# A change to a kernel

A Trainium2 kernel in Tile for eight cores. Each change is traced through the code before it is run; then its result is given, and at the end why.

## The inputs

From the reference program:

~~~python
D_MODEL = 1024
BATCH = 1
SEQ = 1024
DEPTH = 1
CHUNK = 64
Q_BLOCK = 128
PLE_DIM = 256
GLA_HEADS = 4
GLA_DK = D_MODEL // 8
GLA_DV = D_MODEL // 4
GLA_LOWRANK = 16
GLA_TAU = 16.0
SB_HEADS = 8
SB_DH = D_MODEL // 8
GLA_QK = GLA_HEADS * GLA_DK
GLA_V = GLA_HEADS * GLA_DV
SB_W = SB_HEADS * SB_DH
EPS = 1e-6
kernel_name = "hybrid_gla_stickbreak_gated_block"
_drawn_inputs = setup_float32
def setup_float32(seed: int = 0) -> dict:
    key = jax.random.key(0)
    ks = jax.random.split(key, 16)
    d_in = _d_in()
    f32 = jnp.float32
    def nrm(k, shape, fan_in):
        return jax.random.normal(k, shape, f32) * (fan_in ** -0.5)
    def gain(k, shape):
        return 1.0 + 0.05 * jax.random.normal(k, shape, f32)
    return {
        "x": jax.random.normal(ks[0], (BATCH, SEQ, D_MODEL), f32),
        "p": jax.random.normal(ks[1], (DEPTH, BATCH, SEQ, PLE_DIM), f32),
        "g_mix": gain(ks[2], (DEPTH, D_MODEL)),
        "w_in": nrm(ks[3], (DEPTH, D_MODEL, d_in), D_MODEL),
        "w_alpha": nrm(ks[4], (DEPTH, GLA_LOWRANK, GLA_QK), GLA_LOWRANK),
        "b_alpha": 0.5 + 0.1 * jax.random.normal(ks[5], (DEPTH, GLA_QK), f32),
        "g_gla_out": gain(ks[6], (DEPTH, GLA_HEADS, GLA_DV)),
        "w_out_gla": nrm(ks[7], (DEPTH, GLA_V, D_MODEL), GLA_V),
        "w_out_sb": nrm(ks[8], (DEPTH, SB_W, D_MODEL), SB_W),
        "w_out": nrm(ks[9], (DEPTH, D_MODEL, D_MODEL), D_MODEL),
        "g_ple": gain(ks[10], (DEPTH, D_MODEL)),
        "w_ple_gate": nrm(ks[11], (DEPTH, D_MODEL, D_MODEL), D_MODEL),
        "w_ple": nrm(ks[12], (DEPTH, PLE_DIM, D_MODEL), PLE_DIM),
        "g_final": gain(ks[13], (D_MODEL,)),
    }
def setup_float32(seed=0):
    import zlib
    import numpy as np
    out = dict(_drawn_inputs(seed))
    spreads = {}
    factors = {'b_alpha': 4.586, 'g_gla_out': 3.976, 'g_ple': 20.903}
    for name, (base, spread) in spreads.items():
        noise = np.random.default_rng([zlib.crc32(name.encode()), seed]).standard_normal(out[name].shape)
        drawn = base * np.exp(spread * noise) if base else spread * noise
        out[name] = __import__('jax').numpy.asarray(drawn.astype(out[name].dtype))
    for name, factor in factors.items():
        out[name] = (out[name] * factor).astype(out[name].dtype)
    return out
def setup_inputs():
    return {k: jnp.asarray(v).astype(jnp.bfloat16) for k, v in setup_float32(0).items()}
~~~

## The kernel

This version passes the check below. Parts that the changes do not touch are left out, as marked.

~~~python
import numpy as np
import concourse.bass as bass
import concourse.tile as tile
from concourse import libnrt, mybir
from concourse.masks import make_identity
from concourse.kernels.custom_comms.mesh import (
    tile_mesh_allgather_device,
    tile_mesh_alltoall_device,
)
BF = mybir.dt.bfloat16
F16 = mybir.dt.float16
F32 = mybir.dt.float32
ACTF = mybir.ActivationFunctionType
# ... lines 14 to 16 left out
OFF_QA, OFF_KA, OFF_VA, OFF_LR, OFF_GA = 0, 512, 1024, 2048, 2064
# ... lines 18 to 25 left out
def kernel(tc, ins, outs):
# ... lines 27 to 34 left out
    vpid = nc.vector.partition_id()
    from contextlib import ExitStack
    with ExitStack() as st:
        cp = st.enter_context(tc.sbuf_pool(name="const", bufs=1))
        wp = st.enter_context(tc.sbuf_pool(name="wts", bufs=1))
        big = st.enter_context(tc.sbuf_pool(name="big", bufs=1))
        KB = 1024
        RX, RM, RH, RW, RT = 0, 16 * KB, 48 * KB, 64 * KB, 86 * KB
        RB = 94 * KB
        sp = st.enter_context(tc.sbuf_pool(name="sp", bufs=1))
        sb = st.enter_context(tc.sbuf_pool(name="sb", bufs=3))
        pacc = st.enter_context(tc.psum_pool(name="pacc", bufs=3))
        pz = st.enter_context(tc.psum_pool(name="pz", bufs=4))
        po = st.enter_context(tc.psum_pool(name="po", bufs=1))
# ... lines 49 to 80 left out
        wva = big.tile([128, 8, 272], BF, name="wva", offset=wnext[0])
# ... lines 82 to 84 left out
        wal = wp.tile([16, 128], BF, name="wal")
        nc.sync.dma_start(out=wal[:], in_=ins["w_alpha"][0])
        wka = wload(OFF_KA + head * 128, 128, "wka")
        wqa = wload(OFF_QA + head * 128, 128, "wqa")
        x_own = sp.tile([128, 1024], BF, name="x_own")
        p_own = sp.tile([128, 256], BF, name="p_own")
# ... lines 91 to 94 left out
        flag = cp.tile([128, 1], F32, name="flag")
        nc.sync.dma_start(out=flag[:], in_=flag_t[bass.ds(pid, 1), :].rearrange("o p -> p o"))
        wm = big.tile([128, 8, 2048], BF, name="wm", offset=RM)
# ... lines 98 to 105 left out
        wpl = wfull("w_ple", "wpl", 2)
# ... lines 107 to 109 left out
        ident = cp.tile([128, 128], BF, name="ident")
# ... lines 111 to 116 left out
        def rows_to_cols(rows, n, name):
            pt = pz.tile([128, 8, 128], BF, name="pt", tag="z")
# ... lines 119 to 123 left out
        def after(inst, *prev):
            for q in prev:
                tc.add_manual_dep(inst.ins, q.ins.name, NOSYNC, reason="activation table order")
            return inst
        silu_insts, sp_insts, exp_insts, pre = [], [], [], []
        def act_sp(**kw):
            sp_insts.append(after(nc.scalar.activation(func=ACTF.Softplus, **kw), pre[0]))
        def act_el(**kw):
            i = after(nc.scalar.activation(**kw), pre[1])
            exp_insts.append(i)
            return i
        hTo = sp.tile([128, 8, 128], BF, name="hTo")
# ... lines 136 to 138 left out
        def tr_tile(i):
            pt = pz.tile([128, 8, 128], BF, name="pt", tag="z")
# ... lines 141 to 164 left out
            ps = po.tile([128, 512], F32, name="oT")
# ... lines 166 to 171 left out
        def projT(w, col, m, src, lo, n=512, z=False):
            ps = pz.tile([128, 512], F32, name="z", tag="z") if z else pacc.tile([128, 512], F32, name="acc")
            for k in range(8):
                nc.tensor.matmul(ps[:m, :n], lhsT=w[:, k, col:col + m], rhs=src[:, k, lo:lo + n],
                                 start=(k == 0), stop=(k == 7))
            return ps
        xoff = [RX]
        def xtmp(name):
            t = big.tile([128, 512], F32, name=name, offset=xoff[0])
            xoff[0] += 2 * KB
            return t
        def silu_from(ps, rsb, name):
            g = xtmp(name + "_g")
            nc.vector.tensor_tensor(out=g[:], in0=ps, in1=rsb, op=ALU.mult)
            r = sp.tile([128, 512], BF, name=name)
            silu_insts.append(nc.scalar.activation(out=r[:], in_=g[:], func=ACTF.Silu))
            return r
        scale = 128.0 ** -0.5
        sgb, sga = [], []
        qTb = sp.tile([128, 1024], BF, name="qTb")
        kTb = sp.tile([128, 1024], BF, name="kTb")
        def sb_gate(hf, ps):
            sgb.append(silu_from(ps[:], rsB[:, hf * 512:(hf + 1) * 512], f"sgb{hf}"))
        def sb_k(hf, ps):
            sl = slice(hf * 512, (hf + 1) * 512)
            nc.vector.tensor_tensor(out=kTb[:, sl], in0=ps[:], in1=rsB[:, sl], op=ALU.mult)
        def sb_q(hf, ps):
            sl = slice(hf * 512, (hf + 1) * 512)
            nc.vector.scalar_tensor_tensor(out=qTb[:, sl], in0=ps[:], scalar=scale, in1=rsB[:, sl], op0=ALU.mult, op1=ALU.mult)
        ntri = cp.tile([128, 128], F16, name="ntri")
        nc.gpsimd.memset(ntri[:], -1.0)
        nc.gpsimd.affine_select(out=ntri[:], in_=ntri[:], compare_op=ALU.is_gt, fill=0.0, base=0,
                                pattern=[[-1, 128]], channel_multiplier=1)
        nones = cp.tile([128, 128], F16, name="nones")
        nc.gpsimd.memset(nones[:], -1.0)
        m01 = cp.tile([128, 128], F16, name="m01")
        nc.gpsimd.memset(m01[:], 1.0)
        nc.gpsimd.affine_select(out=m01[:], in_=m01[:], compare_op=ALU.is_gt, fill=0.0, base=0,
                                pattern=[[1, 128]], channel_multiplier=-1)
        mpast = cp.tile([128, 4, 128], mybir.dt.int8, name="mpast")
        mfut = cp.tile([128, 4, 128], mybir.dt.int8, name="mfut")
        tm = sb.tile([128, 4, 128], BF, name="tm", tag="q2", bufs=2)
        nc.gpsimd.memset(tm[:], 1.0)
        nc.gpsimd.affine_select(out=tm[:], in_=tm[:], compare_op=ALU.is_ge, fill=0.0, base=0,
                                pattern=[[0, 4], [1, 128]], channel_multiplier=-1)
        nc.gpsimd.memset(tm[0:64, :, 64:128], 0.0)
        nc.gpsimd.tensor_copy(out=mpast[:], in_=tm[:])
        tm2 = sb.tile([128, 4, 128], BF, name="tm2", tag="q2", bufs=2)
        nc.gpsimd.memset(tm2[:], 1.0)
        nc.gpsimd.affine_select(out=tm2[:], in_=tm2[:], compare_op=ALU.is_gt, fill=0.0, base=0,
                                pattern=[[0, 4], [-1, 128]], channel_multiplier=1)
        nc.gpsimd.memset(tm2[64:128, :, 0:64], 0.0)
        nc.gpsimd.tensor_copy(out=mfut[:], in_=tm2[:])
        rmask = cp.tile([128, 8, 64], BF, name="rmask")
        nc.gpsimd.memset(rmask[:], 1.0)
        nc.gpsimd.memset(rmask[:, :, 0:1], 0.0)
        epsb = cp.tile([128, 1], F32, name="epsb")
        nc.gpsimd.memset(epsb[:], EPS)
        warm = big.tile([128, 512], BF, name="warm", offset=RB)
        nc.vector.memset(warm[:], 0.0)
        def warm_up(n):
            ps = po.tile([128, 512], F32, name="oT")
            for _ in range(n):
                nc.tensor.matmul(ps[:], lhsT=warm[:, 0:128], rhs=warm[:], start=True, stop=True)
        hTh = big.tile([128, 8, 512], BF, name="hTh", offset=RT)
        rsBh = sp.tile([128, 512], F32, name="rsBh")
        rsnh = cp.tile([128, 4], F32, name="rsnh")
        st_all = sp.tile([128, 8, 256], BF, name="st_all")
        rso = cp.tile([128, 128], F32, name="rso")
        h2 = lambda n: bass.ds((vpid % 2) * n, n)
        with tc.manual_schedule(engines={mybir.EngineType.PE, mybir.EngineType.Activation, mybir.EngineType.DVE, mybir.EngineType.Pool}):
            warm_up(5)
            gm = rows_to_cols(pm, 8, "gm")
            sumsq_tile(0)
            for i in range(4):
                pt = tr_tile(i)
                nc.vector.tensor_copy(out=hT[:, :, i * 128:(i + 1) * 128], in_=pt[:])
            gain_hT(0)
            sumsq_tile(1)
            sumsq_tile(2)
            sumsq_tile(3)
            warm_up(4)
            ps_g = projT(wgb, 0, 128, hT, 0)
            ps_k = projT(wkb, 0, 128, hT, 0)
            dg = rs_diag(0)
            ps_q = projT(wqb, 0, 128, hT, 0)
            rs_row(0, dg, scalar=True)
            gain_hT(1)
            sumsq_tile(4)
            sumsq_tile(5)
            sumsq_tile(6)
            sumsq_tile(7)
            sb_gate(0, ps_g)
            sb_k(0, ps_k)
            sb_q(0, ps_q)
            ps_g = projT(wgb, 0, 128, hT, 512, z=True)
            ps_k = projT(wkb, 0, 128, hT, 512, z=True)
            nc.vector.tensor_copy(out=hTh[:], in_=hT[:, :, h2(512)])
            nc.vector.tensor_copy(out=hTo[:].rearrange("p k (a t) -> p k a t", a=2),
                                  in_=hT[:].rearrange("p k (a t) -> p k a t", a=2)[:, :, :, bass.ds(vpid * 64, 64)])
            dg = rs_diag(1)
            ps_q = projT(wqb, 0, 128, hT, 512, z=True)
            ps_ga = [projT(wga, 0, 128, hTh, 0, z=True)]
            nc.gpsimd.memset(st_all[:, 0, 0:1], 0.0)
            rs_row(1, dg, scalar=False)
            ps_ga.append(projT(wga, 128, 128, hTh, 0))
            sb_gate(1, ps_g)
            sb_k(1, ps_k)
            nc.vector.tensor_copy(out=rsBh[:], in_=rsB[:, h2(512)])
            nc.vector.tensor_copy(out=rsnh[:], in_=rsn[:, h2(4)])
            sb_q(1, ps_q)
            nc.vector.tensor_copy(out=rso[:].rearrange("p (a t) -> p a t", a=2),
                                  in_=rsB[:].rearrange("p (a t) -> p a t", a=2)[:, :, bass.ds(vpid * 64, 64)])
            for b in range(2):
                sga.append(silu_from(ps_ga[b][:], rsBh[:], f"sga{b}"))
            pcol = rows_to_cols(prow, 11, "pcol")
# ... lines 288 to 295 stand in the diff
                    nc.tensor.matmul(ps[:, bb * 128:(bb + 1) * 128], lhsT=hT[:, k, b * 128:(b + 1) * 128],
# ... lines 297 to 506 stand in the diff
                                     rhs=attn[:, blk, :], start=(blk == 0), stop=False, skip_group_check=True)
# ... lines 508 to 513 stand in the diff
                                 start=False, stop=True, skip_group_check=True)
                q2 = sb.tile([128, 512], BF, name="q2", bufs=2)
                nc.scalar.activation(out=q2[:], in_=o[:], func=ACTF.Square)
                of = sb.tile([128, 512], F32, name="of", tag="t32", bufs=3)
# ... lines 518 to 534 stand in the diff
            rA_inst = nc.gpsimd.tensor_copy(out=rA[:, :, :, a, :],
                                  in_=recvA[:].rearrange("p (h a) f -> p h a f", a=2)[:, :, a, :].rearrange("p h (b t) -> p h b t", b=2))
        wog = wfull("w_out_gla", "wog", off=RX)
        wo = wfull("w_out", "wo", off=RH, later=s8_inst)
        wpg = wfull("w_ple_gate", "wpg", off=RM, later=rA_inst)
        for q in (2, 3, 0, 1):
            after(nc.scalar.activation(out=sm[:, q, :], in_=sm[:, q, :], func=ACTF.Sigmoid), *exp_insts)
        mgT = big.tile([128, 8, 128], BF, name="mgT", offset=RW + 14 * KB)
        uT = big.tile([128, 8, 128], BF, name="uT", offset=RW + 18 * KB)
        t2s = []
        for hf in range(2):
            pb = pacc.tile([128, 512], F32, name="acc")
            blocksT(pb, range(4), lambda k, j: wos[:, k, (4 * hf + j) * 128:(4 * hf + j + 1) * 128], lambda k: recvB[:, k, :], True)
            t2 = big.tile([128, 512], F32, name=f"t2{hf}", offset=RW + (4 + 2 * hf) * KB)
            nc.vector.tensor_tensor(out=t2[:], in0=pb[:], in1=sm[:, 2 + hf, :], op=ALU.mult)
            t2s.append(t2)
        qs = [slice(q * 256, (q + 1) * 256) for q in range(4)]
        def banks():
            return [pz.tile([128, 512], F32, name="z", tag="z") for _ in range(2)]
        def quarter(ps, q):
            return ps[q][:, 0:256] if len(ps) == 4 else ps[q % 2][:, (q // 2) * 256:(q // 2) * 256 + 256]
        def mm(ps, q, ks, lhs, w, fresh):
            for k in ks:
                nc.tensor.matmul(quarter(ps, q), lhsT=lhs(k), rhs=w[:, k, qs[q]],
                                 start=(fresh and k == 0 and q < (4 if len(ps) == 4 else 2)), stop=(k == 7), skip_group_check=True)
        def transpose_q(dst, src, q, gain):
            pt = pacc.tile([128, 2, 128], BF, name="ptq", tag="acc")
            for k in range(2):
                nc.tensor.transpose(pt[:, k, :], src[:, (q * 2 + k) * 128:(q * 2 + k + 1) * 128], ident[:])
            nc.vector.tensor_tensor(out=dst[:, q * 2:q * 2 + 2, :], in0=pt[:],
                                    in1=gain[:, q * 2:q * 2 + 2].unsqueeze(2).to_broadcast([128, 2, 128]), op=ALU.mult)
        def chained(ps, srcT, src, w, gain, fresh, done):
            L = lambda k: srcT[:, k, :]
            for q in range(4):
                mm(ps, q, (0, 1), L, w, fresh)
            if src is not None:
                transpose_q(srcT, src, 2, gain)
            for q in range(4):
                mm(ps, q, (2, 3), L, w, fresh)
            if src is not None:
                transpose_q(srcT, src, 3, gain)
            mm(ps, 0, (4, 5), L, w, fresh)
            if len(ps) == 2:
                mm(ps, 2, (4, 5), L, w, fresh)
            else:
                mm(ps, 1, (4, 5), L, w, fresh)
            mm(ps, 0, (6, 7), L, w, fresh)
            done(0)
            if len(ps) == 4:
                mm(ps, 1, (6, 7), L, w, fresh)
                done(1)
                for q in range(2, 4):
                    mm(ps, q, (4, 5, 6, 7), L, w, fresh)
                    done(q)
                return
            mm(ps, 1, (4, 5, 6, 7), L, w, fresh)
            done(1)
            mm(ps, 2, (6, 7), L, w, fresh)
            done(2)
            mm(ps, 3, (4, 5, 6, 7), L, w, fresh)
            done(3)
        x1 = banks()
        xb = big.tile([128, 1024], BF, name="xb", offset=RW + 16 * KB)
        x2 = big.tile([128, 1024], F32, name="x2", offset=RW + 4 * KB)
        x2g = big.tile([128, 1024], F32, name="x2g", offset=RW)
        yo = big.tile([128, 1024], BF, name="yo", offset=RT + 6 * KB)
        s1 = cp.tile([128, 3], F32, name="s1")
        nc.gpsimd.memset(s1[:, 2:3], EPS)
        s2 = cp.tile([128, 4], F32, name="s2")
        junkv = sb.tile([128, 1024], BF, name="junkv", tag="dgh", bufs=1)
        def sumsq(src, acc):
            junk = sb.tile([128, 1024], BF, name="junk", bufs=1)
            nc.scalar.activation(out=junk[:, 0:256], in_=src, func=ACTF.Square, scale=1.0 / 32, accum_out=acc)
        def rsqrt4(parts, name):
            t = cp.tile([128, 1], F32, name=name)
            nc.vector.tensor_reduce(out=t[:], in_=parts[:], op=ALU.add, axis=mybir.AxisListType.X)
            nc.gpsimd.tensor_tensor(out=t[:], in0=t[:], in1=mhalf[:], op=ALU.pow)
            return t
        def to_x1(q, src):
            nc.tensor.matmul(quarter(x1, q), lhsT=ident[:], rhs=src, start=False, stop=True, skip_group_check=True)
        def x1_done(q):
            nc.vector.tensor_tensor(out=xb[:, qs[q]], in0=quarter(x1, q), in1=x_own[:, qs[q]], op=ALU.add)
            if q == 3:
                for b in range(2):
                    junk = sb.tile([128, 1024], BF, name="junk", bufs=1)
                    nc.scalar.activation(out=junk[:, 0:512], in_=xb[:, b * 512:(b + 1) * 512], func=ACTF.Square, scale=1.0 / 32,
# ... lines 621 to 626 left out
        with tc.manual_schedule(engines={mybir.EngineType.PE}):
            pa = banks()
            for q in range(4):
                blocksT(quarter(pa, q), (2 * q, 2 * q + 1), lambda k, j: wog[:, k, j * 128:(j + 1) * 128],
                        lambda k: rA[:, k // 2, k % 2, :, :].rearrange("p a t -> p (a t)"), q < 2)
                c = slice((q % 2) * 256, (q % 2) * 256 + 256)
                t1 = sb.tile([128, 256], F32, name="t1", bufs=2)
                nc.vector.tensor_tensor(out=t1[:], in0=quarter(pa, q), in1=sm[:, q // 2, c], op=ALU.mult)
                nc.vector.tensor_tensor(out=mgT[:, 2 * q:2 * q + 2, :], in0=t1[:].rearrange("p (j t) -> p j t", j=2),
                                        in1=t2s[q // 2][:, c].rearrange("p (j t) -> p j t", j=2), op=ALU.add)
            chained(x1, mgT, None, wo, None, True, x1_done)
            pg = banks() + [po.tile([128, 512], F32, name="oT"), pacc.tile([128, 512], F32, name="acc")]
# ... lines 639 to 648 left out
        with tc.manual_schedule(engines={mybir.EngineType.PE, mybir.EngineType.Activation, mybir.EngineType.DVE, mybir.EngineType.Pool}):
# ... lines 650 to 678 left out
        with tc.collective(replica_groups=GROUPS, shared_outs=[yall[:]], sems=NP) as cc:
            for arm in tc.SwitchCoreId([mybir.EngineType.Pool], n=128):
# ... lines 681 to 683 left out
                if r == 0:
                    cc.wait_entry_barrier(synchronizes=[])
                    tot = sum(bin(libnrt.get_dma_mask_from_physical(phys[c], phys[0])).count("1") for c in range(1, 8))
                    for q in range(NP):
                        cc.wait_inc(cc.sems[q], tot, acquire=[yall[q * RP:(q + 1) * RP]])
                else:
                    pa = libnrt.PhysicalAddress.from_phys(phys[0])
                    mask = libnrt.get_dma_mask_from_physical(phys[r], phys[0])
                    for q in range(NP):
                        rows = slice(q * RP, (q + 1) * RP)
                        cc.remote_dma(yall[rows, r, :], yo[rows, :], remote_sem=cc.sems[q],
# ... lines 695 to 702 left out
~~~

## The check

Each version is built for the chip and then run in the instruction-level simulator with its race detector on. The run must end, and the outputs must be finite and agree with the reference within bounds. A version can fail by a data race, a semaphore race, a deadlock, NaN or inf, wrong values, a read of memory that it has not written, or a refusal by the build. The simulator fills memory that was never written with NaN and refuses most reads of bytes that still belong to an earlier tile. Tile gives a tile its slot at its first write; tiles of one tag take their slots in the order in which the code first writes them, while other ready work may be reordered; a deadlock over slots is found when the kernel is built. The race detector takes semaphore waits and drains, with what follows from them, as order. Queue order serves between TensorE's matmuls and transposes, except in the row-tile case below; on another engine it does not order a compute instruction's write after an earlier compute instruction's read, whatever the distance. It also counts as data races, when nothing orders them, two engines on one PSUM bank and 32-partition quadrant, reads included; two matmuls from different row tiles of one tiling mode into one bank and quadrant; and two Pool instructions in which different Q7 cores both read or both write the same 16 partitions, the cores being counted from each operand's start partition. A wait on an engine's compute instruction covers its earlier compute instructions. Most reads of SBUF or PSUM bytes last written under another tensor's name are refused, padding included.

## Change 1, to the kernel above

~~~diff
--- before.py
+++ after.py
@@ -288,8 +288,26 @@
             gple, bal, gg = pcol[:, 0:8], pcol[:, 8:9], pcol[:, 9:11]
             pre.append(after(nc.scalar.preload_act_table_set("softplus"), *silu_insts))
         vb = sp.tile([128, 8, 128], BF, name="vb")
+        sendB = sp.tile([128, 8, 128], BF, name="sendB")
+        sendA = sp.tile([128, 8, 128], BF, name="sendA")
+        va = sp.tile([128, 4, 256], BF, name="va")
+        lrN = cp.tile([128, 4, 16], BF, name="lrN")
+        nbal = cp.tile([128, 1], F32, name="nbal")
+        nc.gpsimd.tensor_scalar(out=nbal[:], in0=bal, scalar1=-1.0, scalar2=None, op0=ALU.mult)
+        attn = sp.tile([128, 4, 128], BF, name="attn")
+        nc.gpsimd.memset(attn[:], 0.0)
+        sm = big.tile([128, 4, 512], BF, name="sm", offset=RW + 8 * KB)
+        def acc():
+            return pacc.tile([128, 512], F32, name="acc")
+        def zt():
+            return pz.tile([128, 512], F32, name="z", tag="z")
+        def v_proj(b, ps):
+            for k in range(8):
+                nc.tensor.matmul(ps[:, 0:272], lhsT=hTh[:, k, b * 128:(b + 1) * 128], rhs=wva[:, k, :], start=(k == 0), stop=(k == 7))
+            nc.vector.tensor_scalar(out=lrN[:, b, :], in0=ps[:, 256:272], scalar1=rsnh[:, b:b + 1], scalar2=None, op0=ALU.mult)
+            nc.vector.tensor_scalar(out=va[:, b, :], in0=ps[:, 0:256], scalar1=rsnh[:, b:b + 1], scalar2=None, op0=ALU.mult)
         def sb_v(b2):
-            ps = pacc.tile([128, 512], F32, name="acc")
+            ps = acc()
             for bb in range(4):
                 b = b2 * 4 + bb
                 for k in range(8):
@@ -297,210 +315,270 @@
                                      rhs=wvb[:, k, :], start=(k == 0 and bb == 0), stop=(k == 7), skip_group_check=True)
             nc.vector.tensor_tensor(out=vb[:, b2 * 4:b2 * 4 + 4, :], in0=ps[:].rearrange("p (a b) -> p a b", b=128),
                                     in1=rsn[:, b2 * 4:b2 * 4 + 4].unsqueeze(2).to_broadcast([128, 4, 128]), op=ALU.mult)
-        sendB = sp.tile([128, 8, 128], BF, name="sendB")
-        sendA = sp.tile([128, 8, 128], BF, name="sendA")
         def block(g, j):
             t0 = max(512 * g, 128 * j)
             return t0, 512 * (g + 1) - t0, t0 - 512 * g, 128 * j >= 512 * g
-        def sb_z(g, j):
-            t0, n, _, _ = block(g, j)
-            z = pz.tile([128, 512], F32, name="z", tag="z")
-            nc.tensor.matmul(z[:, :n], lhsT=kTb[:, j * 128:(j + 1) * 128], rhs=qTb[:, t0:t0 + n], start=True, stop=True,
-                             skip_group_check=True)
-            return z
-        Ls, Ms = {}, {}
+        Ls, Ms, zs = {}, {}, {}
         moff = {}
         off = RW
         for g, j in [(1, j) for j in range(8)] + [(0, 0), (0, 2)]:
             moff[g, j] = off
             off += 2 * block(g, j)[1]
         moff[0, 1], moff[0, 3] = RX + 2 * KB, RX + 2 * KB + 768
-        def sb_logs(g):
-            for j in range(4 * g + 3, -1, -1):
+        def sb_z(*blocks):
+            for g, j in blocks:
+                t0, n, _, _ = block(g, j)
+                z = zs[g, j] = zt()
+                nc.tensor.matmul(z[:, :n], lhsT=kTb[:, j * 128:(j + 1) * 128], rhs=qTb[:, t0:t0 + n], start=True, stop=True,
+                                 skip_group_check=True)
+        def sb_L(*blocks):
+            for g, j in blocks:
                 t0, n, o0, diag = block(g, j)
-                z = sb_z(g, j)
-                L = sp.tile([128, n], F16, name=f"L{g}_{j}")
-                act_sp(out=L[:], in_=z[:, :n])
-                M = big.tile([128, n], F16, name=f"M{g}_{j}", offset=moff[g, j])
-                act_sp(out=M[:], in_=z[:, :n], scale=-1.0)
+                L = Ls[g, j] = sp.tile([128, n], F16, name=f"L{g}_{j}")
+                act_sp(out=L[:], in_=zs[g, j][:, :n])
                 if diag:
                     nc.vector.tensor_tensor(out=L[:, 0:128], in0=L[:, 0:128], in1=m01[:], op=ALU.mult)
-                Ls[g, j], Ms[g, j] = L, M
-        nbeta = [0]
-        def sb_attend(g):
-            oT = po.tile([128, 512], F32, name="oT")
-            jmax = 4 * g + 3
-            lacc = None
-            for j in range(jmax, -1, -1):
+        def sb_M(*blocks):
+            for g, j in blocks:
+                n = block(g, j)[1]
+                M = Ms[g, j] = big.tile([128, n], F16, name=f"M{g}_{j}", offset=moff[g, j])
+                act_sp(out=M[:], in_=zs[g, j][:, :n], scale=-1.0)
+        def sb_LM(*blocks):
+            for b in blocks:
+                sb_L(b)
+                sb_M(b)
+        laccs = {}
+        loff = [RT]
+        def sb_lacc(*blocks):
+            for g, j in blocks:
                 t0, n, o0, diag = block(g, j)
+                a = big.tile([128, n], F16, name=f"la{g}_{j}", offset=loff[0])
+                loff[0] += 2 * n
                 L = Ls[g, j]
-                beta = big.tile([128, 512], BF, name=f"beta{g}_{j}", offset=RW + 12 * KB + (nbeta[0] % 4) * KB)
-                nbeta[0] += 1
-                act_el(out=beta[:, :n], in_=Ms[g, j][:], func=ACTF.Exp, scale=-1.0)
-                if diag:
-                    nc.gpsimd.affine_select(out=beta[:, 0:128], in_=beta[:, 0:128], compare_op=ALU.is_gt, fill=0.0, base=0,
-                                            pattern=[[1, 128]], channel_multiplier=-1)
-                z = pz.tile([128, 512], F32, name="z", tag="z")
-                nc.tensor.matmul(z[:, :n], lhsT=ntri[:], rhs=L[:], start=True, stop=True, skip_group_check=True)
-                if lacc is not None:
-                    la, c0 = lacc
-                    nc.tensor.matmul(z[:, c0 - o0:n], lhsT=nones[:], rhs=la[:, c0:512], start=False, stop=True, skip_group_check=True)
-                w = sb.tile([128, 512], BF, name="w", tag="w", bufs=3)
-                act_el(out=w[:, :n], in_=z[:, :n], func=ACTF.Exp)
-                nc.vector.tensor_tensor(out=w[:, :n], in0=w[:, :n], in1=beta[:, :n], op=ALU.mult)
-                if j > 0:
-                    nla = sb.tile([128, 512], F16, name="lacc", tag="lacc", bufs=3)
-                    if lacc is None:
-                        nc.vector.tensor_copy(out=nla[:, o0:512], in_=L[:])
-                    else:
-                        nc.vector.tensor_tensor(out=nla[:, c0:512], in0=la[:, c0:512], in1=L[:, c0 - o0:n], op=ALU.add)
-                        if c0 > o0:
-                            nc.vector.tensor_copy(out=nla[:, o0:c0], in_=L[:, 0:c0 - o0])
-                    lacc = (nla, o0)
-                nc.tensor.matmul(oT[:, o0:o0 + n], lhsT=vb[:, j, :], rhs=w[:, :n], start=(j == jmax), stop=(j == 0),
-                                 skip_group_check=True)
-            nc.vector.tensor_tensor(out=sendB[:, :, g * 64:64 + g * 64], in0=oT[:].rearrange("p (s t) -> p s t", t=64),
+                if (g, j + 1) not in laccs:
+                    nc.vector.tensor_copy(out=a[:], in_=L[:])
+                else:
+                    p = laccs[g, j + 1]
+                    m = p.shape[1]
+                    nc.vector.tensor_tensor(out=a[:, n - m:n], in0=p[:], in1=L[:, n - m:n], op=ALU.add)
+                    if n > m:
+                        nc.vector.tensor_copy(out=a[:, 0:n - m], in_=L[:, 0:n - m])
+                laccs[g, j] = a
+        order = [(0, j) for j in range(3, -1, -1)] + [(1, j) for j in range(7, -1, -1)]
+        cs_, betas, ws, oTs = {}, {}, {}, {}
+        def sb_cum(g, j):
+            n = block(g, j)[1]
+            c = cs_[g, j] = zt()
+            nc.tensor.matmul(c[:, :n], lhsT=ntri[:], rhs=Ls[g, j][:], start=True, stop=True, skip_group_check=True)
+            if (g, j + 1) in laccs:
+                p = laccs[g, j + 1]
+                m = p.shape[1]
+                nc.tensor.matmul(c[:, n - m:n], lhsT=nones[:], rhs=p[:], start=False, stop=True, skip_group_check=True)
+        def sb_beta(i):
+            g, j = order[i]
+            n, diag = block(g, j)[1], block(g, j)[3]
+            b = betas[g, j] = big.tile([128, 512], BF, name=f"beta{g}_{j}", offset=RW + 12 * KB + (i % 4) * KB)
+            act_el(out=b[:, :n], in_=Ms[g, j][:], func=ACTF.Exp, scale=-1.0)
+            if diag:
+                nc.gpsimd.affine_select(out=b[:, 0:128], in_=b[:, 0:128], compare_op=ALU.is_gt, fill=0.0, base=0,
+                                        pattern=[[1, 128]], channel_multiplier=-1)
+        def sb_exp(i):
+            g, j = order[i]
+            n = block(g, j)[1]
+            w = ws[g, j] = sb.tile([128, 512], BF, name="w", tag="w", bufs=4)
+            act_el(out=w[:, :n], in_=cs_[g, j][:, :n], func=ACTF.Exp)
+        def sb_w(i):
+            g, j = order[i]
+            n = block(g, j)[1]
+            w = ws[g, j]
+            nc.vector.tensor_tensor(out=w[:, :n], in0=w[:, :n], in1=betas[g, j][:, :n], op=ALU.mult)
+        def sb_pv(i):
+            g, j = order[i]
+            t0, n, o0, diag = block(g, j)
+            if g not in oTs:
+                oTs[g] = po.tile([128, 512], F32, name="oT")
+            nc.tensor.matmul(oTs[g][:, o0:o0 + n], lhsT=vb[:, j, :], rhs=ws[g, j][:, :n], start=(j == 4 * g + 3), stop=(j == 0),
+                             skip_group_check=True)
+        def sb_out(g):
+            nc.vector.tensor_tensor(out=sendB[:, :, g * 64:64 + g * 64], in0=oTs[g][:].rearrange("p (s t) -> p s t", t=64),
                                     in1=sgb[g][:].rearrange("p (s t) -> p s t", t=64), op=ALU.mult)
-        sm = big.tile([128, 4, 512], BF, name="sm", offset=RW + 8 * KB)
-        def blocksT(ps, js, w, act, fresh):
+        def blocksT(ps, js, w, act, fresh, first=0):
             for i, j in enumerate(js):
                 for k in range(8):
-                    nc.tensor.matmul(ps[:, i * 128:(i + 1) * 128], lhsT=w(k, j), rhs=act(k),
+                    nc.tensor.matmul(ps[:, (first + i) * 128:(first + i + 1) * 128], lhsT=w(k, j), rhs=act(k),
                                      start=(fresh and i == 0 and k == 0), stop=(k == 7), skip_group_check=True)
-        def m_proj(q, z=False):
-            ps = pz.tile([128, 512], F32, name="z", tag="z") if z else pacc.tile([128, 512], F32, name="acc")
-            blocksT(ps, range(4), lambda k, j: wm[:, k, (4 * q + j) * 128:(4 * q + j + 1) * 128], lambda k: hTo[:, k, :], True)
+        def m_part(q, ps, js):
+            blocksT(ps, js, lambda k, j: wm[:, k, (4 * q + j) * 128:(4 * q + j + 1) * 128], lambda k: hTo[:, k, :], js[0] == 0, js[0])
+        def m_out(q, ps):
             nc.vector.tensor_tensor(out=sm[:, q, :].rearrange("p (j t) -> p j t", j=4), in0=ps[:].rearrange("p (j t) -> p j t", j=4),
                                     in1=rso[:].unsqueeze(1).to_broadcast([128, 4, 128]), op=ALU.mult)
-        nbal = cp.tile([128, 1], F32, name="nbal")
-        nc.gpsimd.tensor_scalar(out=nbal[:], in0=bal, scalar1=-1.0, scalar2=None, op0=ALU.mult)
-        va = sp.tile([128, 4, 256], BF, name="va")
-        lrN = cp.tile([128, 4, 16], BF, name="lrN")
-        for b in range(4):
-            if b == 2:
-                sb_logs(0)
-            ps = pacc.tile([128, 512], F32, name="acc")
-            for k in range(8):
-                nc.tensor.matmul(ps[:, 0:272], lhsT=hTh[:, k, b * 128:(b + 1) * 128], rhs=wva[:, k, :], start=(k == 0), stop=(k == 7))
-            nc.vector.tensor_scalar(out=lrN[:, b, :], in0=ps[:, 256:272], scalar1=rsnh[:, b:b + 1], scalar2=None, op0=ALU.mult)
-            nc.vector.tensor_scalar(out=va[:, b, :], in0=ps[:, 0:256], scalar1=rsnh[:, b:b + 1], scalar2=None, op0=ALU.mult)
-        ptl = pz.tile([128, 8, 128], BF, name="pt", tag="z")
-        for b in range(4):
-            nc.tensor.transpose(ptl[0:16, b, :], lrN[:, b, :], ident[:])
-        lrT = big.tile([16, 512], BF, name="lrT", offset=RX + 14 * KB)
-        nc.vector.tensor_copy(out=lrT[:], in_=ptl[0:16, 0:4, :].rearrange("p a b -> p (a b)"))
-        ups = pacc.tile([128, 512], F32, name="acc")
-        nc.tensor.matmul(ups[:], lhsT=wal[:], rhs=lrT[:], start=True, stop=True)
-        xoff[0] = RX
-        spt = xtmp("spt")
-        act_sp(out=spt[:], in_=ups[:], scale=-1.0, bias=nbal[:])
-        sb_logs(1)
-        kps = projT(wka, 0, 128, hTh, 0)
-        kn = big.tile([128, 512], F32, name="kn", offset=RX + 10 * KB)
-        nc.vector.tensor_tensor(out=kn[:], in0=kps[:], in1=rsBh[:], op=ALU.mult)
-        qps = projT(wqa, 0, 128, hTh, 0)
-        qn = big.tile([128, 512], F32, name="qn", offset=RX + 12 * KB)
-        nc.vector.scalar_tensor_tensor(out=qn[:], in0=qps[:], scalar=scale, in1=rsBh[:], op0=ALU.mult, op1=ALU.mult)
-        pre.append(after(nc.scalar.preload_act_table_set("natural_log_exp_and_others"), *sp_insts))
-        cs = big.tile([128, 8, 64], F32, name="cs", offset=RX + 8 * KB)
-        cs2 = cs[:].rearrange("p a b -> p (a b)")
-        nc.vector.tensor_tensor_scan(out=cs2, data0=rmask[:].rearrange("p a b -> p (a b)"), data1=spt[:],
-                                     initial=0.0, op0=ALU.mult, op1=ALU.add)
+        def proj_part(ps, w, ks):
+            for k in ks:
+                nc.tensor.matmul(ps[:], lhsT=w[:, k, :], rhs=hTh[:, k, :], start=(k == 0), stop=(k == 7))
+        kd = sp.tile([128, 512], BF, name="kd")
+        ki = sp.tile([128, 512], BF, name="ki")
+        ke = sp.tile([128, 8, 64], BF, name="ke")
+        qd = sp.tile([128, 512], BF, name="qd")
+        qi = sp.tile([128, 512], BF, name="qi")
+        qD = sp.tile([128, 8, 64], BF, name="qD")
+        keT = sp.tile([128, 4, 128], BF, name="keT")
+        Sb = sp.tile([128, 9, 256], BF, name="Sb")
+        st_mine = sp.tile([128, 256], BF, name="st_mine")
+        recvB = big.tile([128, 8, 128], BF, name="recvB", offset=RB)
+        recvA = big.tile([128, 8, 128], BF, name="recvA", offset=RB + 2 * KB)
+        s8 = sp.tile([128, 256], BF, name="s8")
+        pT = sp.tile([128, 2, 128], BF, name="pT")
+        ple = big.tile([128, 1024], BF, name="ple", offset=RW + 20 * KB)
         eb = sp.tile([128, 8, 64], F32, name="eb")
         enb = sp.tile([128, 8, 64], F32, name="enb")
         eb2 = eb[:].rearrange("p a b -> p (a b)")
         enb2 = enb[:].rearrange("p a b -> p (a b)")
-        act_el(out=enb2, in_=cs2, func=ACTF.Exp, scale=1.0 / 16)
-        act_el(out=eb2, in_=cs2, func=ACTF.Exp, scale=-1.0 / 16)
         ctot = cp.tile([128, 8], F32, name="ctot")
-        nc.vector.tensor_copy(out=ctot[:], in_=cs[:, :, 63])
         cinc = cp.tile([128, 9], F32, name="cinc")
-        nc.vector.memset(cinc[:, 0:1], 0.0)
+        nc.gpsimd.memset(cinc[:, 0:1], 0.0)
         onesf = cp.tile([128, 8], F32, name="onesf")
-        nc.vector.memset(onesf[:], 1.0)
-        nc.vector.tensor_tensor_scan(out=cinc[:, 1:9], data0=onesf[:], data1=ctot[:], initial=0.0,
-                                     op0=ALU.mult, op1=ALU.add)
+        nc.gpsimd.memset(onesf[:], 1.0)
         dpre = cp.tile([128, 8], F32, name="dpre")
-        act_el(out=dpre[:], in_=cinc[:, 0:8], func=ACTF.Exp, scale=-1.0 / 16)
-        kd = sp.tile([128, 512], BF, name="kd")
-        ki = sp.tile([128, 512], BF, name="ki")
-        nc.vector.tensor_tensor(out=kd[:], in0=kn[:], in1=enb2, op=ALU.mult)
-        ke = sp.tile([128, 8, 64], BF, name="ke")
-        nc.vector.tensor_tensor(out=ke[:], in0=kd[:].rearrange("p (a b) -> p a b", b=64),
-                                in1=eb[:, :, 63:64].to_broadcast([128, 8, 64]), op=ALU.mult)
-        nc.gpsimd.tensor_tensor(out=ki[:], in0=kn[:], in1=eb2, op=ALU.mult)
-        sb_v(0)
-        ke2 = ke[:].rearrange("p a b -> p (a b)")
-        keT = sp.tile([128, 2, 4, 128], BF, name="keT")
-        nc.gpsimd.memset(keT[:], 0.0)
-        ptk = pz.tile([128, 8, 128], BF, name="pt", tag="z")
-        for b in range(4):
-            nc.tensor.transpose(ptk[:, b, :], ke2[:, b * 128:(b + 1) * 128], ident[:])
-        for cc in range(2):
-            nc.vector.tensor_copy(out=keT[cc * 64:(cc + 1) * 64, cc], in_=ptk[cc * 64:(cc + 1) * 64, 0:4, :])
-        sb_v(1)
-        Sf = [None]
-        Sb = sp.tile([128, 9, 256], BF, name="Sb")
-        for c2 in range(4):
-            kv = pacc.tile([128, 512], F32, name="acc")
-            for cc in range(2):
-                nc.tensor.matmul(kv[:, cc * 256:(cc + 1) * 256], lhsT=keT[:, cc, c2, :],
-                                 rhs=va[:, c2, :], start=True, stop=True, skip_group_check=True)
-            for cc in range(2):
-                n = c2 * 2 + cc
-                Sn = sb.tile([128, 256], F32, name="Sn", bufs=2)
+        with tc.manual_schedule(engines={mybir.EngineType.PE, mybir.EngineType.Activation, mybir.EngineType.DVE}):
+            v_proj(0, acc())
+            v_proj(1, acc())
+            sb_z((0, 3), (0, 2))
+            v_proj(2, zt())
+            sb_LM((0, 3), (0, 2))
+            v_proj(3, acc())
+            sb_z((0, 1), (0, 0))
+            ptl = pz.tile([128, 8, 128], BF, name="pt", tag="z")
+            for b in range(4):
+                nc.tensor.transpose(ptl[0:16, b, :], lrN[:, b, :], ident[:])
+            lrT = big.tile([16, 512], BF, name="lrT", offset=RX + 14 * KB)
+            nc.vector.tensor_copy(out=lrT[:], in_=ptl[0:16, 0:4, :].rearrange("p a b -> p (a b)"))
+            sb_LM((0, 1))
+            sb_L((0, 0))
+            kps = acc()
+            proj_part(kps, wka, range(0, 3))
+            ups = acc()
+            nc.tensor.matmul(ups[:], lhsT=wal[:], rhs=lrT[:], start=True, stop=True)
+            xoff[0] = RX
+            spt = xtmp("spt")
+            act_sp(out=spt[:], in_=ups[:], scale=-1.0, bias=nbal[:])
+            proj_part(kps, wka, range(3, 8))
+            sb_M((0, 0))
+            cs = big.tile([128, 8, 64], F32, name="cs", offset=RX + 8 * KB)
+            cs2 = cs[:].rearrange("p a b -> p (a b)")
+            nc.vector.tensor_tensor_scan(out=cs2, data0=rmask[:].rearrange("p a b -> p (a b)"), data1=spt[:],
+                                         initial=0.0, op0=ALU.mult, op1=ALU.add)
+            nc.vector.tensor_copy(out=ctot[:], in_=cs[:, :, 63])
+            nc.vector.tensor_tensor_scan(out=cinc[:, 1:9], data0=onesf[:], data1=ctot[:], initial=0.0,
+                                         op0=ALU.mult, op1=ALU.add)
+            kn = big.tile([128, 512], F32, name="kn", offset=RX + 10 * KB)
+            nc.vector.tensor_tensor(out=kn[:], in0=kps[:], in1=rsBh[:], op=ALU.mult)
+            sb_z((1, 7), (1, 6), (1, 5))
+            sb_LM((1, 7), (1, 6), (1, 5))
+            qps = acc()
+            proj_part(qps, wqa, range(0, 2))
+            sb_z((1, 4))
+            proj_part(qps, wqa, range(2, 5))
+            sb_LM((1, 4))
+            sb_z((1, 3))
+            proj_part(qps, wqa, range(5, 8))
+            qn = big.tile([128, 512], F32, name="qn", offset=RX + 12 * KB)
+            nc.vector.scalar_tensor_tensor(out=qn[:], in0=qps[:], scalar=scale, in1=rsBh[:], op0=ALU.mult, op1=ALU.mult)
+            sb_LM((1, 3))
+            sb_lacc((0, 3), (0, 2), (0, 1), (1, 7), (1, 6), (1, 5), (1, 4))
+            sb_z((1, 2), (1, 1))
+            sb_LM((1, 2))
+            sb_v(0)
+            sb_lacc((1, 3))
+            sb_z((1, 0))
+            sb_LM((1, 1), (1, 0))
+            sb_lacc((1, 2))
+            sb_v(1)
+            sb_lacc((1, 1))
+            pre.append(after(nc.scalar.preload_act_table_set("natural_log_exp_and_others"), *sp_insts))
+            act_el(out=enb2, in_=cs2, func=ACTF.Exp, scale=1.0 / 16)
+            act_el(out=eb2, in_=cs2, func=ACTF.Exp, scale=-1.0 / 16)
+            act_el(out=dpre[:], in_=cinc[:, 0:8], func=ACTF.Exp, scale=-1.0 / 16)
+            ps2 = acc()
+            m_part(2, ps2, [0, 1, 2, 3])
+            sb_cum(*order[0])
+            sb_cum(*order[1])
+            nc.vector.tensor_tensor(out=kd[:], in0=kn[:], in1=enb2, op=ALU.mult)
+            nc.vector.tensor_tensor(out=ke[:], in0=kd[:].rearrange("p (a b) -> p a b", b=64),
+                                    in1=eb[:, :, 63:64].to_broadcast([128, 8, 64]), op=ALU.mult)
+            nc.gpsimd.tensor_tensor(out=ki[:], in0=kn[:], in1=eb2, op=ALU.mult)
+            nc.gpsimd.tensor_tensor(out=qi[:], in0=qn[:], in1=enb2, op=ALU.mult)
+            m_out(2, ps2)
+            sb_beta(0)
+            sb_exp(0)
+            sb_beta(1)
+            sb_exp(1)
+            ke2 = ke[:].rearrange("p a b -> p (a b)")
+            ptk = pz.tile([128, 8, 128], BF, name="pt", tag="z")
+            for b in range(4):
+                nc.tensor.transpose(ptk[:, b, :], ke2[:, b * 128:(b + 1) * 128], ident[:])
+            nc.vector.tensor_copy(out=keT[:], in_=ptk[:, 0:4, :])
+            sb_w(0)
+            sb_w(1)
+            kvs = {}
+            def state_kv(c2):
+                kvs[c2] = acc()
+                for cc in range(2):
+                    r = slice(cc * 64, (cc + 1) * 64)
+                    nc.tensor.matmul(kvs[c2][:, cc * 256:(cc + 1) * 256], lhsT=keT[r, c2, :], rhs=va[r, c2, :],
+                                     start=True, stop=True, skip_group_check=True)
+            Sf = [None]
+            def state(n):
+                kv = kvs[n // 2][:, (n % 2) * 256:(n % 2) * 256 + 256]
+                Sn = sb.tile([128, 256], F32, name="Sn", bufs=4)
                 if n == 0:
-                    nc.vector.tensor_copy(out=Sn[:], in_=kv[:, 0:256])
+                    nc.vector.tensor_copy(out=Sn[:], in_=kv)
                 else:
-                    nc.vector.scalar_tensor_tensor(out=Sn[:], in0=Sf[0][:], scalar=eb[:, n, 63:64],
-                                                   in1=kv[:, cc * 256:(cc + 1) * 256], op0=ALU.mult, op1=ALU.add)
+                    nc.vector.scalar_tensor_tensor(out=Sn[:], in0=Sf[0][:], scalar=eb[:, n, 63:64], in1=kv, op0=ALU.mult, op1=ALU.add)
                 nc.gpsimd.tensor_copy(out=Sb[:, n + 1, :], in_=Sn[:])
                 Sf[0] = Sn
-        st_mine = sp.tile([128, 256], BF, name="st_mine")
-        nc.gpsimd.tensor_copy(out=st_mine[:], in_=Sb[:, 8, :])
+            state_kv(0)
+            state_kv(1)
+            ps3 = None
+            for i in range(2, 14):
+                if i < 12:
+                    sb_cum(*order[i])
+                    sb_beta(i)
+                    sb_exp(i)
+                if i - 2 < 8:
+                    state(i - 2)
+                    if i == 9:
+                        nc.gpsimd.tensor_copy(out=st_mine[:], in_=Sb[:, 8, :])
+                if i in (4, 6):
+                    state_kv(i // 2)
+                if i in (3, 5, 7, 9):
+                    if ps3 is None:
+                        ps3 = acc()
+                    m_part(3, ps3, [(i - 3) // 2])
+                sb_pv(i - 2)
+                if i - 2 == 3:
+                    sb_out(0)
+                if i < 12:
+                    sb_w(i)
+                if i == 8:
+                    nc.vector.tensor_tensor(out=qd[:], in0=qn[:], in1=eb2, op=ALU.mult)
+                    nc.gpsimd.tensor_tensor(out=qD[:], in0=qd[:].rearrange("p (a b) -> p a b", b=64),
+                                            in1=dpre[:].unsqueeze(2).to_broadcast([128, 8, 64]), op=ALU.mult)
+                if i in (10, 11):
+                    kk, qq, mk = (kd, qd, mpast) if i == 10 else (ki, qi, mfut)
+                    pp = acc()
+                    for b in range(4):
+                        nc.tensor.matmul(pp[:, b * 128:(b + 1) * 128], lhsT=kk[:, b * 128:(b + 1) * 128],
+                                         rhs=qq[:, b * 128:(b + 1) * 128], start=True, stop=True, skip_group_check=True)
+                    nc.vector.copy_predicated(out=attn[:].rearrange("p a b -> p (a b)"),
+                                              mask=mk[:].rearrange("p a b -> p (a b)"), data=pp[:])
+            sb_out(1)
         tile_mesh_allgather_device(tc, st_all[:], st_mine[:], "R p f -> S p R f", replica_groups=GROUPS)
-        qd = sp.tile([128, 512], BF, name="qd")
-        qi = sp.tile([128, 512], BF, name="qi")
-        qD = sp.tile([128, 8, 64], BF, name="qD")
-        nc.vector.tensor_tensor(out=qd[:], in0=qn[:], in1=eb2, op=ALU.mult)
-        nc.gpsimd.tensor_tensor(out=qi[:], in0=qn[:], in1=enb2, op=ALU.mult)
-        nc.vector.tensor_tensor(out=qD[:], in0=qd[:].rearrange("p (a b) -> p a b", b=64),
-                                in1=dpre[:].unsqueeze(2).to_broadcast([128, 8, 64]), op=ALU.mult)
-        attn = sp.tile([128, 4, 128], BF, name="attn")
-        nc.gpsimd.memset(attn[:], 0.0)
-        for (kk, qq, mm) in ((kd, qd, mpast), (ki, qi, mfut)):
-            pp = pacc.tile([128, 512], F32, name="acc")
-            for b in range(4):
-                nc.tensor.matmul(pp[:, b * 128:(b + 1) * 128], lhsT=kk[:, b * 128:(b + 1) * 128],
-                                 rhs=qq[:, b * 128:(b + 1) * 128], start=True, stop=True, skip_group_check=True)
-            nc.vector.copy_predicated(out=attn[:].rearrange("p a b -> p (a b)"),
-                                      mask=mm[:].rearrange("p a b -> p (a b)"), data=pp[:])
-        sb_attend(0)
-        sb_attend(1)
-        recvB = big.tile([128, 8, 128], BF, name="recvB", offset=RB)
         tile_mesh_alltoall_device(tc, recvB[:], sendB[:], replica_groups=GROUPS)
-        s8 = sp.tile([128, 256], BF, name="s8")
-        recvA = big.tile([128, 8, 128], BF, name="recvA", offset=RB + 2 * KB)
-        ops = []
-        sq = []
-        with tc.manual_schedule(engines={mybir.EngineType.PE, mybir.EngineType.DVE}):
-            pT = sp.tile([128, 2, 128], BF, name="pT")
-            pt = pz.tile([128, 8, 128], BF, name="pt", tag="z")
-            for k in range(2):
-                nc.tensor.transpose(pt[:, k, :], p_own[:, k * 128:(k + 1) * 128], ident[:])
-            nc.vector.tensor_copy(out=pT[:], in_=pt[:, 0:2, :])
-            ple = big.tile([128, 1024], BF, name="ple", offset=RW + 20 * KB)
-            for hf in range(2):
-                ps = pacc.tile([128, 512], F32, name="acc")
-                for k in range(2):
-                    nc.tensor.matmul(ps[:], lhsT=pT[:, k, :], rhs=wpl[:, k, hf * 512:(hf + 1) * 512], start=(k == 0), stop=(k == 1))
-                nc.vector.tensor_copy(out=ple[:, hf * 512:(hf + 1) * 512], in_=ps[:])
-            m_proj(2, z=True)
-            m_proj(3, z=True)
-            s8_inst = nc.vector.tensor_scalar(out=s8[:].unsqueeze(1), in0=st_all[:, bass.ds((vpid // 2) * 2, 1), :], scalar1=flag[:], scalar2=None, op0=ALU.mult)
+        with tc.manual_schedule(engines={mybir.EngineType.PE, mybir.EngineType.Activation, mybir.EngineType.DVE}):
+            m_out(3, ps3)
             os_ = []
             for b in range(2):
-                o = pacc.tile([128, 512], F32, name="acc")
+                o = acc()
                 os_.append(o)
                 for blk in range(4):
                     nc.tensor.matmul(o[:, blk * 128:(blk + 1) * 128], lhsT=va[:, blk, b * 128:(b + 1) * 128],
@@ -508,6 +586,9 @@
                 for n in range(1, 8):
                     nc.tensor.matmul(o[:, n * 64:(n + 1) * 64], lhsT=Sb[:, n, b * 128:(b + 1) * 128],
                                      rhs=qd[:, n * 64:(n + 1) * 64], start=False, stop=False, skip_group_check=True)
+            s8_inst = nc.vector.tensor_scalar(out=s8[:].unsqueeze(1), in0=st_all[:, bass.ds((vpid // 2) * 2, 1), :], scalar1=flag[:], scalar2=None, op0=ALU.mult)
+            ops = []
+            sq = []
             for b in range(2):
                 o = os_[b]
                 nc.tensor.matmul(o[:], lhsT=s8[:, b * 128:(b + 1) * 128], rhs=qD[:].rearrange("p a b -> p (a b)"),
@@ -518,17 +599,30 @@
                 nc.vector.scalar_tensor_tensor(out=of[:], in0=o[:], scalar=gg[:, b:b + 1], in1=sga[b][:], op0=ALU.mult, op1=ALU.mult)
                 ops.append(of)
                 sq.append(q2)
-            m_proj(0, z=True)
-            ssp = pacc.tile([128, 512], F32, name="acc")
+            ps0 = zt()
+            m_part(0, ps0, [0, 1, 2, 3])
+            m_out(0, ps0)
+            ssp = acc()
             for b in range(2):
                 nc.tensor.matmul(ssp[:], lhsT=ones[:], rhs=sq[b][:], start=(b == 0), stop=(b == 1))
             rsg = sb.tile([128, 512], F32, name="rsg", tag="t32", bufs=3)
             act_el(out=rsg[:], in_=ssp[:], func=ACTF.Ln, scale=1.0 / 256, bias=epsb[:])
             act_el(out=rsg[:], in_=rsg[:], func=ACTF.Exp, scale=-0.5)
+            pt = pz.tile([128, 8, 128], BF, name="pt", tag="z")
+            for k in range(2):
+                nc.tensor.transpose(pt[:, k, :], p_own[:, k * 128:(k + 1) * 128], ident[:])
+            nc.vector.tensor_copy(out=pT[:], in_=pt[:, 0:2, :])
+            ps1 = zt()
+            m_part(1, ps1, [0, 1, 2, 3])
             for b in range(2):
                 nc.vector.tensor_tensor(out=sendA[:, :, b * 64:(b + 1) * 64], in0=ops[b][:].rearrange("p (s t) -> p s t", t=64),
                                         in1=rsg[:].rearrange("p (s t) -> p s t", t=64), op=ALU.mult)
-            m_proj(1, z=True)
+            m_out(1, ps1)
+            for hf in range(2):
+                ps = acc()
+                for k in range(2):
+                    nc.tensor.matmul(ps[:], lhsT=pT[:, k, :], rhs=wpl[:, k, hf * 512:(hf + 1) * 512], start=(k == 0), stop=(k == 1))
+                nc.vector.tensor_copy(out=ple[:, hf * 512:(hf + 1) * 512], in_=ps[:])
         tile_mesh_alltoall_device(tc, recvA[:], sendA[:], replica_groups=GROUPS)
         rA = big.tile([128, 4, 2, 2, 64], BF, name="rA", offset=RT)
         for a in range(2):
~~~

### Trace

1. Hunks in order.
 - Hunk 1 hoists `sendB`, `sendA`, `va`, `lrN`, `nbal`, `attn`, `sm` and adds helpers `acc()`, `zt()`, `v_proj`.
 - Hunk 2 replaces `sb_logs`/`sb_attend` by small stages. `la` tiles go at RT, tag "w" gets 4 slots, `m_proj` is split into `m_part` and `m_out`, and `keT` shrinks from `[128, 2, 4, 128]` to `[128, 4, 128]`. `Sn` gets 4 slots, and PE, ACT and DVE run in manual order.
 - Hunk 3 moves `s8_inst` below the first `o` matmuls.
 - Hunk 4 moves the `pT`/`ple` work and the m projections.

2. Space. "w" grows by one 1 KiB slot and `Sn` by two 1 KiB slots. Tag "lacc" (three slots of 1 KiB) goes, and `keT` drops from 2 KiB to 1 KiB. The net change is minus 1 KiB, so no refusal for space follows from these.

3. Do the `la` tiles fit at RT? The element counts are 128+256+384 for g=0 and 128+256+384+4·512 for g=1, 3584 in all, or 7168 bytes. RT to RB is 8 KiB. `hTh` is 8·512·2 = 8 KiB at the same place, and its last reader is `proj_part(qps, wqa, range(5, 8))`. `sb_lacc((0, 3), ...)` is traced after that, and `qn` on DVE, which waits for `qps`, stands before it. The reuse is ordered.

4. M offsets. The g=1 blocks take 5·1024+768+512+256 = 6656 bytes, (0,0) ends at 7680 and (0,2) at 8192, where `sm` begins (RW + 8 KB). Beta fills RW+12 to 16 KB, and `sb_beta(i)` reuses beta i-4, whose reader `sb_w(i-4)` is earlier on DVE. Which weights lie under RW stands in left-out lines. On the printed lines no overlap is wrong.

5. Can the four z slots deadlock in manual order?
 - First trips: z(0,3), z(0,2), the `v_proj(2)` tile and z(0,1) fill four slots. z(0,0) needs one back: L and M of (0,3) on ACT need only earlier PE work, and DVE also drains the `v_proj(2)` tile.
 - `ptl` is next and z(0,2) is freed by M(0,2). ACT's `spt` waits for `ups`, which waits for `lrT`, and all of these precede it on their queues. M(0,0) follows and frees z(0,0) for z(1,4).
 - In the loop, `sb_cum(i)` takes one slot and `sb_exp(i)` frees it. No cycle is found.

6. The three acc slots.
 - `kvs[0]`, `kvs[1]` and `ps3` (i=3) fill them. `state_kv(2)` at i=4 needs `kvs[0]` free: `state(0)` and `state(1)` run at i=2 and 3. Before `state(1)` DVE also waits for `sb_w(2)`, whose inputs come from `sb_cum(2)`, the ACT stages and GpSimd's `affine_select`.
 - `state_kv(3)` at i=6 needs `state(3)`, at i=5. `pp` at i=10 uses a slot freed by `state(5)` at i=7, and at i=11 one freed by `state(7)` at i=9.
 - `po` has one slot. `oTs[1]` starts at i=6, after `sb_out(0)` at i=5. "w" tile i needs `sb_pv(i-4)`, issued at trip i-2. The slots close.

7. Cumulative values. `sb_cum(0, 2)` uses la(0,3) with m=128 and n=256, columns 128 to 256, matching the suffix in `a[:, n - m:n]`. (1,0) reads la(1,1), made by `sb_lacc((1, 1))` before the natural_log preload. (1,7) finds no (1,8) and skips the second matmul. (0,3) in `sb_pv` has start true and clears the bank's bits. (0,2), on columns 256 to 512, overwrites its clear half and adds on the other. The arithmetic holds.

8. Activation tables: every `act_sp` is appended to `sp_insts` before `pre.append(... *sp_insts)`, and every `act_el` depends on `pre[1]`. The order stands.

9. `m_part(3, ps3, [(i - 3) // 2])` at i=3, 5, 7, 9 gives j=0 to 3. Only j=0 passes `fresh` true, so later parts find clear bits in their own columns and overwrite first. `m_out(3, ps3)` follows in the next block. This is complete.

10. Now `state_kv`. The removed code zero-padded `keT`:
 `nc.gpsimd.memset(keT[:], 0.0)`, then `lhsT=keT[:, cc, c2, :], rhs=va[:, c2, :]`,
 so both matmuls contracted over all 128 partitions, one row tile. The new code is
 `r = slice(cc * 64, (cc + 1) * 64)` and `nc.tensor.matmul(kvs[c2][:, cc * 256:(cc + 1) * 256], lhsT=keT[r, c2, :], rhs=va[r, c2, :], ...)`.
 For c2=0, cc=0 the operands are on partitions 0 to 63, so the matmul sits on the row tile at 0. For cc=1 they are on 64 to 127, the row tile at 64. Both have K=64 and 128 output columns, the same tiling mode. The operands are legal, since start partitions 0 and 64 are allowed.

11. Where do the two write? `kvs[c2]` is `[128, 512]` F32, 2048 bytes, exactly one bank. cc=0 writes columns 0 to 255 and cc=1 columns 256 to 511, on all four quadrants. Disjoint columns do not separate them: the Trainium skill's PSUM page says that two TensorE writes from different row tiles of one tiling mode into one bank and quadrant raise the collision error.

12. Does anything order the pair? The two instructions are adjacent on PE, with no other instruction or wait between. Manual order only fixes their issue sequence. Tile gives two TensorE instructions queue order only, and across row tiles of one tiling mode that does not serve. `va[r, c2, :]` and `keT` were complete before the first matmul, so the second carries no fresh wait that would imply completion of the first. The Trainium skill's TensorE page describes different row groups running concurrently. The question stays open on every line and becomes a race, four times over (c2 = 0 to 3).

13. Would the values be wrong besides? Each half contracts its own 64 tokens, equal to the old zero-padded product, and the second start clears bits, not data. Sequentially the numbers are right, so no value fault precedes the race.

14. Remaining places.
 - `ups` has K=16 on the row tile at 0, but it has its own acc bank.
 - `nbal`, the `attn` memset and `cinc[:, 0:1]` are written before their readers, under the same names.
 - GpSimd `qi`, `ki` and `qD` touch SBUF only; `Sb` is copied from `Sn` in SBUF. GpSimd never reads PSUM.
 - `s8_inst` still reads `st_all` after the allgather in trace order, and `wo = wfull(... later=s8_inst)` finds it defined.
 - `ple`, at RW+20 KB for 2 KiB, ends at RT. Its `pT` is written before use.

15. Weighing. No slot cycle, space refusal or missing writer was found, so the build should succeed. The certain fault is the pair in `state_kv`, first met at `state_kv(0)`. The forecast is that the detector reports a PSUM data race between the cc=0 and cc=1 matmuls.

Verdict before the run: it fails with a data race (chance of passing: 4 in 100).

### Result

The version failed with a data race.

~~~text
concourse.bass_interp.WorkerRaceCondition: Worker process crashed during simulation: 1 (exit code 1), 2 (exit code 1), 3 (exit code 1), 4 (exit code 1), 5 (exit code 1), 6 (exit code 1), 7 (exit code 1), 8 (exit code 1)
Worker 1 raised bass_rust.PsumBankConflict: PSUM bank conflict (core 0): PE WRITE(acc_801) and the earlier PE WRITE(acc_801) both use PSUM bank 1, partitions 0-31, and nothing orders them: the earlier instruction is PE instruction #560 and engine PE is only synchronized with PE instructions through #558. PSUM collision: two Tensor Engine matmuls from different row tiles (stationary operands at SBUF partitions 0 and 64, tiling mode 64x128) write the same PSUM bank quadrant (partitions 0-127 and 0-127) without ordering. The PE array runs different row tiles of one tiling mode concurrently; on tr [cut]
Prior Instruction I-802 :  PE Matmult out=[dt.float32@acc_801_set:[[512, 128], [1, 256]]] in=[dt.bfloat16@va_451_set:[[1024, 64], [1, 256]], dt.bfloat16@keT_464_set:[[512, 64], [1, 128]]] start_tensor_calc=True stop_tensor_calc=True tile_size=(64, 128) tile_position=(0, 0) ldweights=False  layer=timed_kernel
Current Instruction I-803 :  PE Matmult out=[dt.float32@acc_801_set+256:[[512, 128], [1, 256]]] in=[dt.bfloat16@va_451_set+65536:[[1024, 64], [1, 256]], dt.bfloat16@keT_464_set+32768:[[512, 64], [1, 128]]] start_tensor_calc=True stop_tensor_calc=True tile_size=(64, 128) tile_position=(64, 0) ldweights=False  update:S[PE_88]+=2 layer=timed_kernel
Prior Instruction Traceback:
File "kernel.py", line 539, in kernel
state_kv(0)
File "kernel.py", line 527, in state_kv
nc.tensor.matmul(kvs[c2][:, cc * 256:(cc + 1) * 256], lhsT=keT[r, c2, :], rhs=va[r, c2, :],
~~~

## Trying a fix

Steps 10 to 12 found this fault: I-802 and I-803 are the `cc=0` and `cc=1` matmuls of `state_kv(0)`, at tile positions (0, 0) and (64, 0), both into `acc_801`. PE is synchronized only through #558, before #560. A repair must put both on one row tile.

~~~diff
--- before.py
+++ after.py
@@ -422,5 +422,6 @@
         qi = sp.tile([128, 512], BF, name="qi")
         qD = sp.tile([128, 8, 64], BF, name="qD")
-        keT = sp.tile([128, 4, 128], BF, name="keT")
+        keT = sp.tile([128, 2, 4, 128], BF, name="keT")
+        nc.gpsimd.memset(keT[:], 0.0)
         Sb = sp.tile([128, 9, 256], BF, name="Sb")
         st_mine = sp.tile([128, 256], BF, name="st_mine")
@@ -517,5 +518,6 @@
             for b in range(4):
                 nc.tensor.transpose(ptk[:, b, :], ke2[:, b * 128:(b + 1) * 128], ident[:])
-            nc.vector.tensor_copy(out=keT[:], in_=ptk[:, 0:4, :])
+            for cc in range(2):
+                nc.vector.tensor_copy(out=keT[cc * 64:(cc + 1) * 64, cc], in_=ptk[cc * 64:(cc + 1) * 64, 0:4, :])
             sb_w(0)
             sb_w(1)
@@ -524,6 +526,5 @@
                 kvs[c2] = acc()
                 for cc in range(2):
-                    r = slice(cc * 64, (cc + 1) * 64)
-                    nc.tensor.matmul(kvs[c2][:, cc * 256:(cc + 1) * 256], lhsT=keT[r, c2, :], rhs=va[r, c2, :],
+                    nc.tensor.matmul(kvs[c2][:, cc * 256:(cc + 1) * 256], lhsT=keT[:, cc, c2, :], rhs=va[:, c2, :],
                                      start=True, stop=True, skip_group_check=True)
             Sf = [None]
~~~

Both matmuls now contract over 128 partitions, so queue order serves for the shared bank; the zero half of `keT` keeps each sum to its own 64 tokens. The three acc slots are used as before. `keT` grows by 1 KiB, which brings the net space against the kernel before the change to zero. The memset precedes both copies in the code and Tile orders them. The remaining risk is a second fault in the rest of the manual order, hidden by the early stop. Chance of passing: 85 in 100.

The patched version passed the check.

The run confirms that full-height operands close the fault and that no second fault was hidden behind it; the patched version was not run on a chip. The patch cures the fault rather than quieting the check. It gives up the smaller `keT`, its single copy and the two K=64 row tiles that could overlap, and keeps the rest of the change. That a repair must put both matmuls on one row tile was too strict: a PSUM tile of its own for each of the two, and so a bank of its own, would also keep them apart.

## Why change 1 failed

Queue order does not serve between two TensorE writes from different row tiles of one tiling mode into one bank and quadrant, whatever their columns. The rule comes from the check's text and the PSUM skill page. Before the change, the zero rows of `keT` kept both matmuls of a pair at full height on one row tile, so queue order was enough. A chip is at risk too: that page records error 1004 at four or more fp32 columns per matmul.

The trace in hindsight. The forecast was right, by the true cause; steps 10, 11 and 12 decide it and hold.

The byte count of step 4 holds: the code adds `2 * block(g, j)[1]`, five blocks at 1024 plus 768, 512 and 256, which is 6656, then 1024 for (0,0) and 512 for (0,2), ending at 8192. Step 4 left the weights under RW to left-out lines.

To carry over. When a zero-padded full-height matmul is replaced by partition-sliced ones, check whether operands starting at different row tiles of one tiling mode still write one PSUM bank and quadrant, since queue order on TensorE does not order those writes.
